# A change to a kernel

A Trainium2 kernel in Tile for eight cores. Each change is traced through the code before it is run; then its result is given, and at the end why.

## The inputs

From the reference program:

~~~python
D_MODEL = 2048
BATCH = 1
SEQ = 256
DEPTH = 2
HEAD_DIM = 128
N_Q_HEADS = 8
N_KV_HEADS = 2
GQA_GROUP = N_Q_HEADS // N_KV_HEADS
N_MEM_HEADS = 4
MEM_TOKENS = 256
SGU_GROUPS = 4
SGU_CHUNK = 128
Q_BLOCK = 128
GRID_W = 64
ROPE_THETA = 10000.0
N_BRANCH = 3
EPS = 1e-6
D_FF = -(-8 * D_MODEL // (3 * 256)) * 256
SGU_WIDTH = SGU_GROUPS * HEAD_DIM
Q_WIDTH = N_Q_HEADS * HEAD_DIM
KV_WIDTH = N_KV_HEADS * HEAD_DIM
MEM_WIDTH = N_MEM_HEADS * HEAD_DIM
GATE_WIDTH = N_BRANCH * D_MODEL
IN_WIDTH = 2 * SGU_WIDTH + Q_WIDTH + 2 * KV_WIDTH + MEM_WIDTH + GATE_WIDTH
SPLIT_IDX = [2 * SGU_WIDTH,
             2 * SGU_WIDTH + Q_WIDTH,
             2 * SGU_WIDTH + Q_WIDTH + KV_WIDTH,
             2 * SGU_WIDTH + Q_WIDTH + 2 * KV_WIDTH,
             2 * SGU_WIDTH + Q_WIDTH + 2 * KV_WIDTH + MEM_WIDTH]
kernel_name = "hybrid_gated_sgu_gqa_memxattn_encoder"
_drawn_inputs = setup_float32
def setup_float32(seed: int = 0) -> dict:
    key = jax.random.key(0)
    ks = jax.random.split(key, 24)
    f32 = jnp.float32
    def nrm(k, shape, fan_in):
        return jax.random.normal(k, shape, f32) * (fan_in ** -0.5)
    def gain(k, shape):
        return 1.0 + 0.05 * jax.random.normal(k, shape, f32)
    L = DEPTH
    return {
        "x": jax.random.normal(ks[0], (BATCH, SEQ, D_MODEL), f32),
        "mem": jax.random.normal(ks[1], (BATCH, MEM_TOKENS, D_MODEL), f32),
        "norm_mix": gain(ks[2], (L, D_MODEL)),
        "w_in": nrm(ks[3], (L, D_MODEL, IN_WIDTH), D_MODEL),
        "gate_b": 0.01 * jax.random.normal(ks[4], (L, N_BRANCH, D_MODEL), f32),
        "sgu_norm": gain(ks[5], (L, HEAD_DIM)),
        "sgu_w": nrm(ks[6], (L, SGU_GROUPS, SGU_CHUNK, SGU_CHUNK), SGU_CHUNK),
        "sgu_b": 1.0 + 0.05 * jax.random.normal(ks[7], (L, SGU_GROUPS, SGU_CHUNK), f32),
        "q_norm": gain(ks[8], (L, HEAD_DIM)),
        "k_norm": gain(ks[9], (L, HEAD_DIM)),
        "mem_norm": gain(ks[10], (L, D_MODEL)),
        "w_mem_kv": nrm(ks[11], (L, D_MODEL, 2 * MEM_WIDTH), D_MODEL),
        "mq_norm": gain(ks[12], (L, HEAD_DIM)),
        "mk_norm": gain(ks[13], (L, HEAD_DIM)),
        "w_br_sgu": nrm(ks[14], (L, SGU_WIDTH, D_MODEL), SGU_WIDTH),
        "w_br_attn": nrm(ks[15], (L, Q_WIDTH, D_MODEL), Q_WIDTH),
        "w_br_mem": nrm(ks[16], (L, MEM_WIDTH, D_MODEL), MEM_WIDTH),
        "w_out": nrm(ks[17], (L, D_MODEL, D_MODEL), D_MODEL),
        "norm_ffn": gain(ks[18], (L, D_MODEL)),
        "w_gate_up": nrm(ks[19], (L, D_MODEL, 2 * D_FF), D_MODEL),
        "w_down": nrm(ks[20], (L, D_FF, D_MODEL), D_FF),
    }
def setup_float32(seed=0):
    import zlib
    import numpy as np
    out = dict(_drawn_inputs(seed))
    spreads = {}
    factors = {'gate_b': 8.0,
     'q_norm': 8.0,
     'k_norm': 8.0,
     'mem_norm': 8.0,
     'mq_norm': 8.0,
     'mk_norm': 8.0}
    for name, (base, spread) in spreads.items():
        noise = np.random.default_rng([zlib.crc32(name.encode()), seed]).standard_normal(out[name].shape)
        drawn = base * np.exp(spread * noise) if base else spread * noise
        out[name] = __import__('jax').numpy.asarray(drawn.astype(out[name].dtype))
    for name, factor in factors.items():
        out[name] = (out[name] * factor).astype(out[name].dtype)
    return out
def setup_inputs():
    return {k: jnp.asarray(v).astype(jnp.bfloat16) for k, v in setup_float32(0).items()}
~~~

## The kernel

This version passes the check below.

~~~python
import numpy as np
import concourse.bass as bass
from concourse import mybir
BF = mybir.dt.bfloat16
F16 = mybir.dt.float16
F32 = mybir.dt.float32
ACT = mybir.ActivationFunctionType
ALU = mybir.AluOpType
AX = mybir.AxisListType
ET = mybir.EngineType
ALL = [list(range(8))]
EPS = 1e-6
D = 2048
FS = 704
def input_shard_spec():
    a = ("core_a", "core_b", "hbm")
    return {
        "gate_b": (None, None, a),
        "norm_ffn": (None, a),
        "w_out": (None, None, a),
        "w_down": (None, a, None),
        "w_br_sgu": (None, None, a),
        "w_br_attn": (None, None, a),
        "w_br_mem": (None, None, a),
    }
def rope_consts():
    half = 64
    inv = 10000.0 ** (-np.arange(0, half, 2, dtype=np.float32) / half)
    t = np.arange(256)
    ar = (t // 64).astype(np.float32)[:, None] * inv[None, :]
    ac = (t % 64).astype(np.float32)[:, None] * inv[None, :]
    c = np.concatenate([np.cos(ar), np.cos(ar), np.cos(ac), np.cos(ac)], 1)
    s = np.concatenate([-np.sin(ar), np.sin(ar), -np.sin(ac), np.sin(ac)], 1)
    o = np.stack([c, s], 0).reshape(2, 2, 128, 128).transpose(2, 0, 1, 3)
    return np.ascontiguousarray(o.astype(np.float32))
def kernel(tc, ins, outs):
    from contextlib import ExitStack
    with ExitStack() as es:
        _body(es, tc, ins, outs)
def _body(es, tc, ins, outs):
    nc = tc.nc
    out = outs[0]
    pid = nc.partition_id()
    V, S, P, T, SP = nc.vector, nc.scalar, nc.gpsimd, nc.tensor, nc.sync
    pool = es.enter_context(tc.sbuf_pool(name="sb", bufs=1))
    wp = es.enter_context(tc.sbuf_pool(name="w", bufs=1))
    tp = es.enter_context(tc.sbuf_pool(name="tmp", bufs=2))
    pp = es.enter_context(tc.psum_pool(name="ps", bufs=8))
    def ps(shape, dt=F32):
        return pp.tile(shape, dt, name="ps", tag="ps")
    def sb(shape, dt, name, bufs=None, tag=None):
        kw = {"name": name}
        if tag:
            kw["tag"] = tag
        if bufs:
            kw["bufs"] = bufs
        return tp.tile(shape, dt, **kw)
    xg = pool.tile([128, 2, 8, 256], F16, name="xg")
    x1g = pool.tile([128, 2, 8, 256], F16, name="x1g")
    yg = pool.tile([128, 2, 8, 256], F16, name="yg")
    bg = pool.tile([128, 2, 8, 256], F16, name="bg")
    rb = [pool.tile([128, 8, 256], BF, name=f"rb{b}") for b in range(2)]
    g1 = pool.tile([128, 8, 2, 130], F16, name="g1")
    gm0 = pool.tile([128, 8, 2, 64], F32, name="gm")
    gm = [gm0, gm0]
    sg1 = pool.tile([128, 8, 2], F32, name="sg1")
    sg2 = pool.tile([128, 8, 2], F32, name="sg2")
    res = pool.tile([128, 2, 256], F32, name="res")
    ygb = yg[:].bitcast(BF)
    ident = pool.tile([128, 128], BF, name="ident")
    identh = pool.tile([128, 128], F16, name="identh")
    identf = pool.tile([128, 128], F32, name="identf")
    onesf = pool.tile([128, 128], F32, name="onesf")
    onesb = pool.tile([128, 2], BF, name="onesb")
    vecs = pool.tile([52, 128], BF, name="vecs")
    vec0 = pool.tile([16, 128], BF, name="vec0")
    vt = pool.tile([128, 68], F32, name="vt")
    rope = sb([128, 2, 2, 128], F32, "rope", bufs=1, tag="ape")
    shared = [xg[:], x1g[:], yg[:], bg[:], rb[0][:], rb[1][:], g1[:], gm0[:],
              sg1[:], sg2[:]]
    cc = es.enter_context(tc.collective(replica_groups=ALL, shared_outs=shared, sems=32))
    sem_i = [0]
    tick = pool.tile([1, 1], F32, name="tick")
    def bcast(dst, src, pattern, kind="repeat"):
        s = cc.sems[sem_i[0]]
        sem_i[0] += 1
        inc = cc.remote_dma_broadcast_einops(dst, src, remote_sem=s, **{kind: pattern})
        cc.wait_inc(s, inc, acquire=[dst])
    es.enter_context(tc.manual_schedule(engines={ET.PE, ET.SP, ET.DVE, ET.Activation, ET.Pool}))
    wq = []
    hold = []
    def sync_dep(a, b, why):
        tc.add_manual_dep(a.ins, b.ins.name,
                          mybir.DependencyInfo(mybir.DependencyClass.Sync, mybir.DependencyReason.DATA), reason=why)
    def wdma(dst, src):
        d = SP.dma_start(out=dst, in_=src)
        if len(wq) >= 3:
            sync_dep(d, wq[-3], "dma window")
        while hold:
            sync_dep(d, hold.pop(), "exchange first")
        wq.append(d)
        return d
    W = {}
    def load_small(l):
        wi = ins["w_in"][l].rearrange("(r b p) n -> p b r n", b=2, p=128)
        W["s", l] = []
        for b in range(2):
            t = wp.tile([128, 8, 384], BF, name=f"ws{b}")
            for o, c0, n in ((0, 0, 64), (64, 512, 64), (128, 1024, 128), (256, 2048, 64), (320, 2560, 64)):
                wdma(t[:, :, o:o + n], wi[:, b, :, bass.ds(pid * n + c0, n)])
            W["s", l].append(t)
    def load_mem(l):
        wm = ins["w_mem_kv"][l].rearrange("(k p) n -> p k n", p=128)
        t = wp.tile([128, 16, 128], BF, name="wm")
        wdma(t[:, :, 0:64], wm[:, :, bass.ds(pid * 64, 64)])
        wdma(t[:, :, 64:128], wm[:, :, bass.ds(pid * 64 + 512, 64)])
        W["m", l] = t
    def load_gates(l):
        wi = ins["w_in"][l].rearrange("(r b p) n -> p b r n", b=2, p=128)
        for b in range(2):
            for br in range(3):
                t = wp.tile([128, 8, 256], BF, name="wg", tag="wbig", bufs=8)
                wdma(t[:], wi[:, b, :, bass.ds(pid * 256 + 3072 + br * 2048, 256)])
                W["g", l, b, br] = t
    def load_br(l):
        t = wp.tile([128, 8, 256], BF, name="wbsm")
        wdma(t[0:64], ins["w_br_sgu"][l].rearrange("(r p) n -> p r n", p=64))
        wdma(t[64:128], ins["w_br_mem"][l].rearrange("(r p) n -> p r n", p=64))
        W["bsm", l] = t
        t = wp.tile([128, 8, 256], BF, name="wba")
        wdma(t[:], ins["w_br_attn"][l].rearrange("(r p) n -> p r n", p=128))
        W["ba", l] = t
    def load_out(l):
        wo = ins["w_out"][l].rearrange("(r b p) n -> p b r n", b=2, p=128)
        for b in range(2):
            t = wp.tile([128, 8, 256], BF, name=f"wo{b}")
            wdma(t[:], wo[:, b])
            W["o", l, b] = t
    def load_gu(l, pieces):
        wu = ins["w_gate_up"][l].rearrange("(r b p) n -> p b r n", b=2, p=128)
        for i in pieces:
            b, h = i // 4, i % 4
            if True:
                t = wp.tile([128, 2, 2, FS], BF, name="wu", tag="wbig", bufs=8)
                for ab in range(2):
                    wdma(t[:, :, ab, :], wu[:, b, 2 * h:2 * h + 2, bass.ds(pid * FS + ab * 5632, FS)])
                W["u", l, b, h] = t
    def load_down(l):
        for j in range(6):
            n = 128 if j < 5 else 64
            t = wp.tile([n, 2048], BF, name=f"wd{j}")
            wdma(t[:], ins["w_down"][l][j * 128:j * 128 + n])
            W["d", l, j] = t
    xs = [x1g[:, c].rearrange("p r t -> p (r t)").bitcast(BF) for c in range(2)]
    ms = [rb[c][:].rearrange("p r t -> p (r t)") for c in range(2)]
    xown = sb([128, 2, 256], BF, "xown", bufs=1, tag="ysb")
    xr = ins["x"].rearrange("b (c p) d -> p (b c) d", p=128)
    mr = ins["mem"].rearrange("b (c p) d -> p (b c) d", p=128)
    SP.dma_start(out=vec0[:], in_=ins["norm_mix"][0].rearrange("(k p) -> k p", p=128))
    wdma(xs[0], xr[:, 0])
    wdma(xs[1], xr[:, 1])
    S.dma_start(out=vecs[0:32], in_=ins["mem_norm"].rearrange("l (k p) -> (l k) p", p=128))
    S.dma_start(out=vecs[32:34], in_=ins["norm_mix"][1][bass.ds(pid * 256, 256)].rearrange("(k p) -> k p", p=128))
    S.dma_start(out=vecs[34:38], in_=ins["norm_ffn"].rearrange("l (k p) -> (l k) p", p=128))
    S.dma_start(out=vecs[38:50], in_=ins["gate_b"].rearrange("l x (k p) -> (l x k) p", p=128))
    S.dma_start(out=vecs[50:52], in_=ins["sgu_b"][:, bass.ds(pid // 2, 1), :].rearrange("l o p -> (l o) p"))
    rc = nc.inline_tensor(rope_consts(), name="ropeconst")
    S.dma_start(out=rope[:], in_=rc[:, :, :, :])
    gq = sb([128, 4, 2, 128], BF, "gq", bufs=1, tag="mpe")
    gsg = pool.tile([128, 2, 64], BF, name="gsg")
    for i, nm in enumerate(("q_norm", "k_norm", "mq_norm", "mk_norm")):
        P.dma_start(out=gq[:, i], in_=ins[nm][:, :].partition_broadcast(128))
    P.dma_start(out=gsg[:],
                in_=ins["sgu_norm"][:, bass.ds((pid % 2) * 64, 64)].partition_broadcast(128))
    swr = sb([128, 2, 128], BF, "swr", bufs=1, tag="vsel")
    P.dma_start(out=swr[:], in_=ins["sgu_w"][:, bass.ds(pid // 2, 1), :, :].rearrange("l o p q -> p (l o) q"))
    load_small(0)
    SP.dma_start(out=xown[:], in_=ins["x"][:, :, bass.ds(pid * 256, 256)].rearrange("b (c p) d -> p (b c) d", p=128))
    wdma(ms[0], mr[:, 0])
    wdma(ms[1], mr[:, 1])
    mhalf = pool.tile([128, 2], F32, name="mhalf")
    V.memset(mhalf[:], -0.5)
    V.memset(onesf[:], 1.0)
    V.memset(onesb[:], 1.0)
    P.memset(identf[:], 0.0)
    P.affine_select(out=identf[:], in_=identf[:], compare_op=ALU.not_equal, fill=1.0, base=0,
                    pattern=[[-1, 128]], channel_multiplier=1)
    V.tensor_copy(ident[:], identf[:])
    V.tensor_copy(identh[:], identf[:])
    mh6 = pool.tile([128, 6], F32, name="mh6")
    V.memset(mh6[:], -0.5)
    def rstd_from(dst, ss, n, m=1.0):
        w = dst.shape[-1]
        P.tensor_scalar(dst, ss, m / n, EPS * m, ALU.mult, ALU.add)
        P.tensor_tensor(dst, dst, mh6[:, 0:w], ALU.pow)
    pv0 = ps([128, 1024], BF)
    T.transpose(pv0[:, 0:16], vec0[:], ident[0:16, 0:16])
    V.tensor_copy(vt[:, 0:16], pv0[:, 0:16])
    gl = sb([128, 1], F32, "gl", bufs=1)
    def act_table(fn):
        S.activation(gl[:], mhalf[:, 0:1], fn)
    act_table(ACT.Gelu)
    junk = yg[:, 0].rearrange("p r t -> p (r t)")
    ssq = pool.tile([128, 2], F32, name="ssq")
    rs = pool.tile([128, 2], F32, name="rs")
    for c in range(2):
        S.activation(junk, xs[c], ACT.Square, accum_out=ssq[:, c:c + 1])
    rstd_from(rs[:], ssq[:], D)
    for k4 in range(4):
        t = ps([128, 4, 256], BF)
        for j in range(4):
            for c in range(2):
                T.transpose(t[:, j, c * 128:(c + 1) * 128], xs[c][:, (k4 * 4 + j) * 128:(k4 * 4 + j + 1) * 128], ident[:])
        for j in range(4):
            k = k4 * 4 + j
            if j < 3:
                V.tensor_scalar(xg[:, k % 2, k // 2, :], t[:, j, :], vt[:, k:k + 1], None, ALU.mult)
            else:
                S.activation(xg[:, k % 2, k // 2, :], t[:, j, :], ACT.Copy, scale=vt[:, k:k + 1])
    tabs = [pool.tile([128, 4, 2, 128], F16, name=f"tab{l}") for l in range(2)]
    gmm = pool.tile([128, 2, 128], F32, name="gmm")
    gsf = pool.tile([128, 2, 64], F32, name="gsf")
    swT = pool.tile([128, 2, 128], BF, name="swT")
    def late_prep():
        pv = ps([128, 1024], BF)
        T.transpose(pv[:, 0:52], vecs[:], ident[0:52, 0:52])
        V.tensor_copy(vt[:, 16:68], pv[:, 0:52])
        t = ps([128, 4, 256], BF)
        for b in range(2):
            for c in range(2):
                T.transpose(t[:, b, c * 128:(c + 1) * 128], xown[:, c, b * 128:(b + 1) * 128], ident[:])
        V.tensor_copy(res[:], t[:, 0:2, :])
        t = ps([128, 1024], BF)
        for l in range(2):
            T.transpose(t[:, l * 128:(l + 1) * 128], swr[:, l, :], ident[:])
        V.tensor_copy(swT[:], t[:, 0:256].rearrange("p (l q) -> p l q", l=2))
        rope_tabs(P, 1)
        V.tensor_scalar(gsf[:], gsg[:], 128 ** 0.5, None, ALU.mult)
        P.tensor_tensor(gmm[:], gq[:, 2], gq[:, 3], ALU.mult)
    def rope_tabs(E, l):
        tab = tabs[l]
        for i in range(2):
            g = gq[:, i, l, :]
            gb = g.unsqueeze(1).broadcast_to([128, 2, 128])
            E.tensor_tensor(tab[:, 2 * i], rope[:, 0], gb, ALU.mult)
            gv = g.rearrange("p (h s d) -> p h s d", h=2, s=2)
            for c in range(2):
                tv = tab[:, 2 * i + 1, c, :].rearrange("p (h s d) -> p h s d", h=2, s=2)
                rv = rope[:, 1, c, :].rearrange("p (h s d) -> p h s d", h=2, s=2)
                for x in range(2):
                    E.tensor_tensor(tv[:, :, x, :], rv[:, :, x, :], gv[:, :, 1 - x, :], ALU.mult)
    memT = pool.tile([128, 16, 256], BF, name="memT")
    mssq = pool.tile([128, 2], F32, name="mssq")
    rsm = pool.tile([128, 2], F32, name="rsm")
    def mem_prep():
        for c in range(2):
            S.activation(junk, ms[c], ACT.Square, accum_out=mssq[:, c:c + 1])
        rstd_from(rsm[:], mssq[:], D)
        for k4 in range(4):
            t = ps([128, 4, 256], BF)
            for j in range(4):
                for c in range(2):
                    T.transpose(t[:, j, c * 128:(c + 1) * 128], ms[c][:, (k4 * 4 + j) * 128:(k4 * 4 + j + 1) * 128], ident[:])
            if k4 % 2:
                V.tensor_copy(memT[:, k4 * 4:k4 * 4 + 4, :], t[:])
            else:
                S.activation(memT[:, k4 * 4:k4 * 4 + 4, :], t[:], ACT.Copy)
    MK = {}
    def mem_scale(E, l):
        wm = W["m", l]
        for h in range(2):
            k = slice(h * 8, h * 8 + 8)
            E.tensor_tensor(wm[:, k, :].bitcast(F16), wm[:, k, :],
                            vt[:, 16 + 16 * l + 8 * h:24 + 16 * l + 8 * h].unsqueeze(2).broadcast_to([128, 8, 128]), ALU.mult)
    def mem_kv(l):
        wms = W["m", l][:].bitcast(F16)
        t = ps([128, 2, 128])
        for c in range(2):
            for k in range(16):
                T.matmul(t[:, c, :], memT[:, k, c * 128:(c + 1) * 128], wms[:, k, :], start=(k == 0), stop=(k == 15))
        mks = pool.tile([128, 2, 64], F32, name="mks")
        mvo = pool.tile([128, 2, 64], F16, name=f"mvo{l}")
        for c in range(2):
            V.tensor_scalar(mks[:, c, :], t[:, c, 0:64], rsm[:, c:c + 1], None, ALU.mult)
        for c in range(2):
            V.tensor_scalar(mvo[:, c, :], t[:, c, 64:128], rsm[:, c:c + 1], None, ALU.mult)
        MK[l] = mvo
        return mks
    def mk_send(l, mks):
        bcast(gm[l][:], mks[:], "R p c d -> S p R c d")
    def mk_prep(l):
        mksel = sb([128, 2, 128], F32, "mksel", bufs=1)
        V.tensor_copy(mksel[:].rearrange("p c (r d) -> p r c d", r=2), gm[l][:, bass.ds((pid // 2) * 2, 2), :, :])
        st = sb([128, 2], F32, "mkst")
        jk = sb([128, 128], BF, "jk")
        for c in range(2):
            S.activation(jk[:], mksel[:, c, :], ACT.Square, accum_out=st[:, c:c + 1])
        rstd_from(st[:], st[:], 128)
        mkn = sb([128, 2, 128], F32, "mkn", bufs=1)
        for c in range(2):
            V.scalar_tensor_tensor(mkn[:, c, :], mksel[:, c, :], st[:, c:c + 1], gmm[:, l, :], ALU.mult, ALU.mult)
        t = ps([128, 512], F32)
        for c in range(2):
            T.transpose(t[:, c * 128:(c + 1) * 128], mkn[:, c, :], identf[:])
        mkT = sb([128, 2, 256], F16, "mkT", bufs=1)
        V.tensor_copy(mkT[:, 0, :], t[:, 0:256])
        V.tensor_tensor(mkT[:, 1, :], t[:, 0:256], mkT[:, 0, :], ALU.subtract)
        return mkT
    def make_rsbc(rs_):
        t = ps([128, 2, 128])
        for c in range(2):
            dg = sb([128, 128], F32, "dg", bufs=2)
            V.tensor_scalar(dg[:], identf[:], rs_[:, c:c + 1], None, ALU.mult)
            T.matmul(t[:, c, :], onesf[:], dg[:], start=True, stop=True)
        o = sb([128, 256], F32, "rsbc")
        S.activation(o[:], t[:].rearrange("p c t -> p (c t)"), ACT.Copy)
        return o
    def softmax_exp(scores, scale, pref):
        mx = sb([128, 2], F32, pref + "mx")
        V.reduce_max(mx[:], scores[:], axis=AX.X)
        nb = sb([128, 2], F32, pref + "nb")
        V.scalar_tensor_tensor(nb[:], mx[:], -1.0, scale, ALU.mult, ALU.mult)
        pe = sb([128, 2, 256], F16, pref + "pe", bufs=1)
        sm = sb([128, 2], F32, pref + "sm")
        for c in range(2):
            S.activation(pe[:, c, :], scores[:, c, :], ACT.Exp, bias=nb[:, c:c + 1], scale=scale[:, c:c + 1],
                         accum_out=sm[:, c:c + 1])
        return pe, sm
    def softmax_T(pe, sm, pref):
        rc_ = sb([128, 2], F32, pref + "rc")
        V.reciprocal(rc_[:], sm[:])
        dg = sb([128, 2, 128], F16, "dgs", bufs=2)
        for c in range(2):
            V.tensor_scalar(dg[:, c, :], identh[:], rc_[:, c:c + 1], None, ALU.mult)
        t = ps([128, 2, 256])
        for c in range(2):
            for kc in range(2):
                T.matmul(t[:, kc, c * 128:(c + 1) * 128], pe[:, c, kc * 128:(kc + 1) * 128], dg[:, c, :],
                         start=True, stop=True)
        pt = sb([128, 2, 256], F16, pref + "pt", bufs=1)
        S.activation(pt[:, 0, :], t[:, 0, :], ACT.Copy)
        V.tensor_copy(pt[:, 1, :], t[:, 1, :])
        return pt
    def layer(l, rs, chunk, mk_pre=None, mk_pre2=None):
        tab = tabs[l]
        psg = {}
        gq_ = []
        def gate_mm(b):
            for br in range(3):
                for R in range(8):
                    for blk in range(2):
                        def f(b=b, br=br, R=R, blk=blk):
                            if br not in psg:
                                psg[br] = ps([128, 2, 256])
                            T.matmul(psg[br][:, blk, :], W["g", l, b, br][:, R, blk * 128:(blk + 1) * 128],
                                     xg[:, b, R, :], start=(b == 0 and R == 0 and blk == 0),
                                     stop=(b == 1 and R == 7 and blk == 1))
                        yield f
        def pump(n):
            for _ in range(n):
                if gq_:
                    gq_.pop(0)()
        psA = [ps([128, 384]) for _ in range(2)]
        def small(b):
            for c in range(2):
                for R in range(8):
                    T.matmul(psA[c][:], xg[:, b, R, c * 128:(c + 1) * 128], W["s", l][b][:, R, :],
                             start=(b == 0 and R == 0), stop=(b == 1 and R == 7))
        r2 = lambda x: x[:].rearrange("p c (r d) -> p r c d", r=2)
        qv = lambda x: x.rearrange("p c (h s d) -> p (c h) s d", h=2, s=2)
        def rope_ops(dst, z, ti, pref):
            ra = sb([128, 2, 128], F16, "ra", bufs=2)
            rb_ = sb([128, 2, 128], F16, "rbt", bufs=2)
            V.tensor_tensor(ra[:], z[:], tab[:, ti], ALU.mult)
            for i in range(2):
                V.tensor_tensor(qv(rb_[:])[:, :, i, :], qv(z[:])[:, :, 1 - i, :], qv(tab[:, ti + 1])[:, :, i, :], ALU.mult)
            V.tensor_tensor(dst[:], ra[:], rb_[:], ALU.add)
        gq_.extend(gate_mm(0))
        gq_.extend(gate_mm(1))
        if l == 0:
            small(0)
            small(1)
            rsb = rs
        else:
            small(0)
            rsb = rs()
            pump(16)
            mkT = mk_prep(l)
            small(1)
        send = sb([128, 2, 130], F16, "send", bufs=1)
        uv = sb([128, 2, 128], F16, "uv", bufs=1)
        vss = sb([128, 2], F32, "vss", bufs=1)
        jk = sb([128, 128], BF, "jk")
        for c in range(2):
            S.activation(uv[:, c, :], psA[c][:, 0:128], ACT.Gelu, scale=rsb[:, c:c + 1])
            V.tensor_scalar(send[:, c, 0:128], psA[c][:, 256:384], rsb[:, c:c + 1], None, ALU.mult)
        for c in range(2):
            S.activation(jk[:, 0:64], uv[:, c, 64:128], ACT.Square, accum_out=vss[:, c:c + 1])
        V.tensor_copy(send[:, :, 128:129].bitcast(BF), vss[:].unsqueeze(2))
        V.tensor_tensor(send[:, :, 129:130].bitcast(BF), vss[:].unsqueeze(2), send[:, :, 128:129].bitcast(BF), ALU.subtract)
        bcast(g1[:], send[:], "R p c d -> S p R c d")
        chunk("g1")
        zq = sb([128, 2, 128], F16, "zq", bufs=1)
        qss = sb([128, 2], F32, "qss", bufs=1)
        for c in range(2):
            S.activation(zq[:, c, :], psA[c][:, 128:256], ACT.Copy, scale=rsb[:, c:c + 1])
        for c in range(2):
            S.activation(jk[:], psA[c][:, 128:256], ACT.Square, scale=rsb[:, c:c + 1], accum_out=qss[:, c:c + 1])
        qr = sb([128, 2, 128], F16, "qr", bufs=1)
        rope_ops(qr, zq, 0, "q")
        qs = sb([128, 2], F32, "qs", bufs=1)
        rstd_from(qs[:], qss[:], 128)
        act_table(ACT.Exp)
        if l == 0:
            mk_pre()
        else:
            pump(40)
        t = ps([128, 1024], F16)
        for c in range(2):
            T.transpose(t[:, c * 128:(c + 1) * 128], qr[:, c, :], identh[:])
        qT = sb([128, 256], F16, "qT", bufs=1)
        S.activation(qT[:], t[:, 0:256], ACT.Copy)
        rsbc = make_rsbc(rsb)
        if l == 1:
            pump(12)
        else:
            mk_pre2()
            pump(4)
        ksel = sb([128, 2, 128], F16, "ksel", bufs=1)
        vsel = sb([128, 2, 128], F16, "vsel", bufs=1)
        qsel = sb([128, 2, 128], F16, "qsel", bufs=1)
        ss6 = sb([128, 6], F32, "ss6", bufs=1)
        V.tensor_copy(r2(ksel), g1[:, bass.ds((pid // 4) * 2, 2), :, 0:64])
        V.tensor_copy(r2(qsel), g1[:, bass.ds((pid // 2) * 2, 2), :, 64:128])
        V.tensor_reduce(ss6[:, 4:6], g1[:, bass.ds((pid // 2) * 2, 2), :, 128:130].bitcast(BF).rearrange("p r c n -> p c r n"),
                        axis=AX.XY, op=ALU.add)
        for c in range(2):
            S.activation(jk[:], ksel[:, c, :], ACT.Square, accum_out=ss6[:, c:c + 1])
        rstd_from(ss6[:, 0:2], ss6[:, 0:2], 128, 128.0)
        for c in range(2):
            S.activation(jk[:], qsel[:, c, :], ACT.Square, accum_out=ss6[:, 2 + c:3 + c])
        rstd_from(ss6[:, 2:6], ss6[:, 2:6], 128, 128.0)
        P.tensor_copy(r2(vsel), g1[:, bass.ds((pid // 4) * 2 + 4, 2), :, 0:64])
        kst, mst, sst = ss6[:, 0:2], ss6[:, 2:4], ss6[:, 4:6]
        t = ps([128, 1024], F16)
        for c in range(2):
            T.transpose(t[:, c * 128:(c + 1) * 128], qsel[:, c, :], identh[:])
        mqT = sb([128, 256], F16, "mqT", bufs=1)
        S.activation(mqT[:], t[:, 0:256], ACT.Copy)
        kr = sb([128, 2, 128], F16, "kr", bufs=1)
        rope_ops(kr, ksel, 2, "k")
        pump(10)
        dk = sb([128, 2, 128], F16, "dgs", bufs=2)
        for c in range(2):
            V.tensor_scalar(dk[:, c, :], identh[:], kst[:, c:c + 1], None, ALU.mult)
        t = ps([128, 2, 128])
        for c in range(2):
            T.matmul(t[:, c, :], kr[:, c, :], dk[:, c, :], start=True, stop=True)
        kT = sb([128, 256], F16, "kT", bufs=1)
        V.tensor_copy(kT[:], t[:].rearrange("p c t -> p (c t)"))
        if l == 0:
            mkT = mk_prep(l)
        smc = ps([128, 2, 256])
        def smc_mm(i):
            for c in range(2):
                T.matmul(smc[:, c, :], mqT[:, c * 128:(c + 1) * 128], mkT[:, i, :], start=(c == 0 and i == 0),
                         stop=(c == 1 and i == 1))
        if l == 1:
            smc_mm(0)
            smc_mm(1)
        pump(2)
        sc = ps([128, 2, 256])
        for c in range(2):
            T.matmul(sc[:, c, :], qT[:, c * 128:(c + 1) * 128], kT[:], start=True, stop=True)
        pea, sma = softmax_exp(sc, qs[:], "a")
        if l == 0:
            smc_mm(0)
            smc_mm(1)
        pem, smm = softmax_exp(smc, mst, "m")
        vh = sb([128, 2, 64], F16, "vh", bufs=1)
        for c in range(2):
            V.scalar_tensor_tensor(vh[:, c, :], uv[:, c, 64:128], sst[:, c:c + 1], gsf[:, l, :], ALU.mult, ALU.mult)
        pump(8)
        pta = softmax_T(pea, sma, "a")
        ysb = sb([128, 2, 256], F16, "ysb", bufs=1)
        t2 = ps([128, 2, 64])
        for c in range(2):
            T.matmul(t2[:, c, :], swT[:, l, :], vh[:, c, :], start=True, stop=True)
        pump(2)
        t = ps([128, 256])
        for kc in range(2):
            T.matmul(t[:], vsel[:, kc, :], pta[:, kc, :], start=(kc == 0), stop=(kc == 1))
        S.activation(ysb[:, 0, :], t[:], ACT.Copy)
        bcast(bg[:, 0], ysb[:, 0, :], "R p t -> S p R t")
        ptm = softmax_T(pem, smm, "m")
        ysg = sb([128, 2, 64], F16, "ysg", bufs=1)
        for c in range(2):
            V.scalar_tensor_tensor(ysg[:, c, :], t2[:, c, :], vt[:, 66 + l:67 + l], uv[:, c, 0:64], ALU.add, ALU.mult)
        t = ps([128, 1024], F16)
        for c in range(2):
            T.transpose(t[0:64, c * 128:(c + 1) * 128], ysg[:, c, :], identh[:])
        V.tensor_copy(ysb[0:64, 1, :], t[0:64, 0:256])
        t = ps([128, 256])
        for kc in range(2):
            T.matmul(t[64:128, :], MK[l][:, kc, :], ptm[:, kc, :], start=(kc == 0), stop=(kc == 1))
        S.activation(ysb[64:128, 1, :], t[64:128, :], ACT.Copy)
        bcast(bg[:, 1], ysb[:, 1, :], "R p t -> S p R t")
        chunk("bg")
        pump(96)
        gt = {}
        hb = sb([128, 6], F32, "hb", bufs=1)
        V.tensor_single_scalar(hb[:], vt[:, 54 + 6 * l:60 + 6 * l], 0.5, ALU.mult)
        for br in (1, 0, 2):
            tt = sb([128, 2, 256], F16, "gtt", bufs=2)
            V.tensor_tensor(tt[:], psg[br][:], rsbc[:].unsqueeze(1).broadcast_to([128, 2, 256]), ALU.mult)
            g = sb([128, 2, 256], F16, f"gt{br}", bufs=1)
            for blk in range(2):
                S.activation(g[:, blk, :], tt[:, blk, :], ACT.Tanh, bias=hb[:, 2 * br + blk:2 * br + blk + 1], scale=0.5)
            gt[br] = g
        ysend = sb([128, 2, 256], F16, "ysend", bufs=1)
        for blk in range(2):
            pa = ps([128, 256])
            psg_ = ps([128, 256])
            pm_ = ps([128, 256])
            cs = slice(blk * 128, (blk + 1) * 128)
            for R in range(8):
                T.matmul(pa[:], W["ba", l][:, R, cs], bg[:, 0, R, :], start=(R == 0), stop=(R == 7))
            for R in range(8):
                T.matmul(psg_[:], W["bsm", l][0:64, R, cs], bg[0:64, 1, R, :], start=(R == 0), stop=(R == 7))
                T.matmul(pm_[:], W["bsm", l][64:128, R, cs], bg[64:128, 1, R, :], start=(R == 0), stop=(R == 7))
            ta = sb([128, 256], F16, "ta", bufs=6, tag="f1")
            tb = sb([128, 256], F16, "tb", bufs=6, tag="f1")
            td = sb([128, 256], F16, "td", bufs=6, tag="f1")
            V.scalar_tensor_tensor(ta[:], gt[1][:, blk, :], 1.0, pa[:], ALU.add, ALU.mult)
            V.scalar_tensor_tensor(tb[:], gt[0][:, blk, :], 1.0, psg_[:], ALU.add, ALU.mult)
            V.tensor_tensor(ta[:], ta[:], tb[:], ALU.add)
            V.scalar_tensor_tensor(td[:], gt[2][:, blk, :], 1.0, pm_[:], ALU.add, ALU.mult)
            V.tensor_tensor(ysend[:, blk, :], ta[:], td[:], ALU.add)
            bcast(yg[:, blk], ysend[:, blk, :], "R p t -> S p R t")
        chunk("yg")
        po = [ps([128, 256]) for _ in range(2)]
        x1s = sb([128, 2, 256], F16, "x1s", bufs=1, tag="xsd")
        sq = sb([128, 2, 256], BF, "sq", bufs=1, tag="sqd")
        for blk in range(2):
            for R in range(8):
                T.matmul(po[blk][:], W["o", l, 0][:, R, blk * 128:(blk + 1) * 128], yg[:, 0, R, :], start=(R == 0), stop=False)
        for blk in range(2):
            for R in range(8):
                T.matmul(po[blk][:], W["o", l, 1][:, R, blk * 128:(blk + 1) * 128], yg[:, 1, R, :], start=False, stop=(R == 7))
            V.scalar_tensor_tensor(res[:, blk, :], po[blk][:], 0.5, res[:, blk, :], ALU.mult, ALU.add)
            V.tensor_scalar(x1s[:, blk, :], res[:, blk, :], vt[:, 50 + 2 * l + blk:51 + 2 * l + blk], None, ALU.mult)
            bcast(x1g[:, blk], x1s[:, blk, :], "R p t -> S p R t")
            S.activation(sq[:, blk, :], res[:, blk, :], ACT.Square)
        chunk("x1")
        return sq
    def stat_bcast(sq, dst):
        t = ps([128, 2, 2])
        for c in range(2):
            for blk in range(2):
                T.matmul(t[:, c, 0:1], sq[:, blk, c * 128:(c + 1) * 128], onesb[:, 0:1], start=(blk == 0), stop=(blk == 1))
        st = sb([128, 2], F32, "stt")
        V.tensor_copy(st[:], t[:, :, 0])
        bcast(dst[:], st[:], "R p c -> S p R c")
    def stat_rs(src):
        r = sb([128, 2], F32, "rstot")
        V.tensor_reduce(r[:], src[:].rearrange("p r c -> p c r"), axis=AX.X, op=ALU.add)
        rstd_from(r[:], r[:], D)
        return r
    def ffn(l, sq, chunk):
        pairs = [ps([128, 2, 256]) for _ in range(5)]
        tail = ps([128, 256])
        def gu(j, b, R):
            w = W["u", l, b, R // 2][:, R % 2]
            kw = dict(start=(b == 0 and R == 0), stop=(b == 1 and R == 7))
            if j < 5:
                for ab in range(2):
                    T.matmul(pairs[j][:, ab, :], w[:, ab, j * 128:(j + 1) * 128], x1g[:, b, R, :],
                             start=(b == 0 and R == 0 and ab == 0), stop=(b == 1 and R == 7 and ab == 1))
            else:
                for ab in range(2):
                    T.matmul(tail[ab * 64:ab * 64 + 64, :], w[:, ab, 640:704], x1g[:, b, R, :], **kw)
        for h in range(4):
            for j in range(6):
                for R in range(2 * h, 2 * h + 2):
                    gu(j, 0, R)
            if h == 0:
                stat_bcast(sq, sg1)
                rs1 = stat_rs(sg1)
            if h == 2:
                rb1 = make_rsbc(rs1)
        hs = {}
        for j in (5, 0, 1, 2, 3, 4):
            for R in range(8):
                gu(j, 1, R)
            n = 128 if j < 5 else 64
            pa = pairs[j][:, 0, :] if j < 5 else tail[0:64, :]
            pb = pairs[j][:, 1, :] if j < 5 else tail[64:128, :]
            t1 = sb([128, 256], F16, "t1", bufs=6, tag="f1")
            th = sb([128, 256], F16, "th", bufs=6, tag="f1")
            t2 = sb([128, 256], F16, "t2", bufs=6, tag="f1")
            h = sb([128, 256], BF, f"h{j}", bufs=1)
            V.tensor_tensor(t1[0:n], pa, rb1[0:n], ALU.mult)
            S.activation(th[0:n], t1[0:n], ACT.Tanh, scale=0.5)
            V.scalar_tensor_tensor(t2[0:n], pb, 0.5, rb1[0:n] if j < 5 else rb1[64:128], ALU.mult, ALU.mult)
            V.scalar_tensor_tensor(t1[0:n], th[0:n], 1.0, t1[0:n], ALU.add, ALU.mult)
            (V if j >= 3 and j < 5 else P).tensor_tensor(h[0:n], t1[0:n], t2[0:n], ALU.mult)
            hs[j] = h
        x2s = sb([128, 2, 256], F16 if l == 0 else BF, "x2s", bufs=1, tag="xsd")
        sq2 = sb([128, 2, 256], BF, "sq2", bufs=1, tag="sqd")
        def down(b, Rps):
            ts = {Rp: ps([128, 2, 256]) for Rp in Rps}
            parts = [((5, 0, 1, 2, 3, 4),)] if len(Rps) == 1 else [((5, 0, 1, 2),), ((3, 4),)]
            for (js,) in parts:
                for Rp in Rps:
                    for i in range(2):
                        d0 = (4 * Rp + 2 * i + b) * 128
                        for j in js:
                            n = 128 if j < 5 else 64
                            T.matmul(ts[Rp][:, i, :], W["d", l, j][0:n, d0:d0 + 128], hs[j][0:n, :],
                                     start=(j == 5 and i == 0), stop=(j == 4 and i == 1))
                    if js[-1] == 4:
                        if Rp % 2:
                            V.tensor_copy(ygb[:, b, 2 * Rp:2 * Rp + 2, :], ts[Rp][:])
                        else:
                            S.activation(ygb[:, b, 2 * Rp:2 * Rp + 2, :], ts[Rp][:], ACT.Copy)
        def fold(b):
            if l == 0:
                t = ps([128, 256])
                for R in range(8):
                    T.matmul(t[:], ident[:], rb[b][:, R, :], start=(R == 0), stop=(R == 7))
                V.tensor_tensor(res[:, b, :], t[:], res[:, b, :], ALU.add)
                V.tensor_scalar(x2s[:, b, :], res[:, b, :], vt[:, 48 + b:49 + b], None, ALU.mult)
                bcast(xg[:, b], x2s[:, b, :], "R p t -> S p R t")
                S.activation(sq2[:, b, :], res[:, b, :], ACT.Square)
                return
            t = ps([128, 2, 128])
            for c in range(2):
                cs = slice(c * 128, (c + 1) * 128)
                T.matmul(t[:, c, :], res[:, b, cs], identf[:], start=(c == 0), stop=False)
            for c in range(2):
                cs = slice(c * 128, (c + 1) * 128)
                for R in range(8):
                    T.matmul(t[:, c, :], rb[b][:, R, cs], ident[:], start=False, stop=(R == 7 and c == 1))
            fin = x2s[:, b, :].rearrange("p (c d) -> p c d", c=2)
            V.tensor_copy(fin, t[:])
            fv = xg[:, b].bitcast(BF).rearrange("p r (c d) -> p r c d", c=2)
            bcast(fv, fin, "R p c d -> S p R c d")
            ov = out[0].rearrange("(c p) (r b d) -> b c p r d", p=128, b=2, d=128)
            for c in range(2):
                SP.dma_start(out=ov[b, c], in_=fv[:, :, c, :])
        if l == 0:
            act_table(ACT.Gelu)
        down(0, (0, 1))
        down(0, (2,))
        down(0, (3,))
        bcast(rb[0][:], ygb[:, 0], "R p S t -> S p R t", kind="rearrange")
        chunk("a0")
        for Rp in range(3):
            down(1, (Rp,))
        fold(0)
        chunk("f0")
        down(1, (3,))
        bcast(rb[1][:], ygb[:, 1], "R p S t -> S p R t", kind="rearrange")
        chunk("a1")
        fold(1)
        chunk("f1")
        return sq2
    rope_tabs(V, 0)
    def mk0():
        late_prep()
        mem_prep()
    def mk0b():
        mem_scale(V, 0)
        mk_send(0, mem_kv(0))
    mk1 = []
    def chunk0(w):
        hold.append(P.memset(tick[:], 0.0))
        if w == "g1":
            load_mem(0)
            load_gates(0)
            load_br(0)
        elif w == "bg":
            load_out(0)
            load_gu(0, [0])
        elif w == "yg":
            load_gu(0, [1])
        elif w == "x1":
            load_gu(0, range(2, 8))
            load_down(0)
            load_small(1)
            load_mem(1)
            load_gates(1)
        elif w == "a0":
            mem_scale(P, 1)
        elif w == "a1":
            mk1.append(mem_kv(1))
        elif w == "f1":
            load_br(1)
            load_out(1)
    def chunk1(w):
        hold.append(P.memset(tick[:], 0.0))
        if w == "g1":
            load_gu(1, [0, 1])
            load_down(1)
        elif w == "bg":
            load_gu(1, [2])
        elif w == "yg":
            load_gu(1, [3])
        elif w == "x1":
            load_gu(1, range(4, 8))
    sq = layer(0, rs, chunk0, mk0, mk0b)
    sq2 = ffn(0, sq, chunk0)
    def rs_l1():
        stat_bcast(sq2, sg2)
        mk_send(1, mk1[0])
        return stat_rs(sg2)
    sq = layer(1, rs_l1, chunk1)
    ffn(1, sq, chunk1)
~~~

## The check

Each version is built for the chip and then run in the instruction-level simulator with its race detector on. The run must end, and the outputs must be finite and agree with the reference within bounds. A version can fail by a data race, a semaphore race, a deadlock, NaN or inf, wrong values, a read of memory that it has not written, or a refusal by the build. The simulator fills memory that was never written with NaN and refuses most reads of bytes that still belong to an earlier tile. Tile gives a tile its slot at its first write; tiles of one tag take their slots in the order in which the code first writes them, while other ready work may be reordered; a deadlock over slots is found when the kernel is built. The race detector takes semaphore waits and drains, with what follows from them, as order. Queue order serves between TensorE's matmuls and transposes, except in the row-tile case below; on another engine it does not order a compute instruction's write after an earlier compute instruction's read, whatever the distance. It also counts as data races, when nothing orders them, two engines on one PSUM bank and 32-partition quadrant, reads included; two matmuls from different row tiles of one tiling mode into one bank and quadrant; and two Pool instructions in which different Q7 cores both read or both write the same 16 partitions, the cores being counted from each operand's start partition. A wait on an engine's compute instruction covers its earlier compute instructions. Most reads of SBUF or PSUM bytes last written under another tensor's name are refused, padding included.

## Change 1, to the kernel above

~~~diff
--- before.py
+++ after.py
@@ -106,7 +106,7 @@
         W["s", l] = []
         for b in range(2):
             t = wp.tile([128, 8, 384], BF, name=f"ws{b}")
-            for o, c0, n in ((0, 0, 64), (64, 512, 64), (128, 1024, 128), (256, 2048, 64), (320, 2560, 64)):
+            for o, c0, n in ((128, 1024, 128), (0, 0, 64), (64, 512, 64), (256, 2048, 64), (320, 2560, 64)):
                 wdma(t[:, :, o:o + n], wi[:, b, :, bass.ds(pid * n + c0, n)])
             W["s", l].append(t)
     def load_mem(l):
@@ -115,10 +115,11 @@
         wdma(t[:, :, 0:64], wm[:, :, bass.ds(pid * 64, 64)])
         wdma(t[:, :, 64:128], wm[:, :, bass.ds(pid * 64 + 512, 64)])
         W["m", l] = t
-    def load_gates(l):
+    def load_gates(l, pieces=range(6)):
         wi = ins["w_in"][l].rearrange("(r b p) n -> p b r n", b=2, p=128)
-        for b in range(2):
-            for br in range(3):
+        for i in pieces:
+            b, br = i // 3, i % 3
+            if True:
                 t = wp.tile([128, 8, 256], BF, name="wg", tag="wbig", bufs=8)
                 wdma(t[:], wi[:, b, :, bass.ds(pid * 256 + 3072 + br * 2048, 256)])
                 W["g", l, b, br] = t
@@ -253,9 +254,6 @@
     mssq = pool.tile([128, 2], F32, name="mssq")
     rsm = pool.tile([128, 2], F32, name="rsm")
     def mem_prep():
-        for c in range(2):
-            S.activation(junk, ms[c], ACT.Square, accum_out=mssq[:, c:c + 1])
-        rstd_from(rsm[:], mssq[:], D)
         for k4 in range(4):
             t = ps([128, 4, 256], BF)
             for j in range(4):
@@ -265,10 +263,15 @@
                 V.tensor_copy(memT[:, k4 * 4:k4 * 4 + 4, :], t[:])
             else:
                 S.activation(memT[:, k4 * 4:k4 * 4 + 4, :], t[:], ACT.Copy)
+    def mem_stats():
+        for c in range(2):
+            S.activation(junk, ms[c], ACT.Square, accum_out=mssq[:, c:c + 1])
+    def mem_rstd():
+        rstd_from(rsm[:], mssq[:], D)
     MK = {}
-    def mem_scale(E, l):
+    def mem_scale(E, l, hs=(0, 1)):
         wm = W["m", l]
-        for h in range(2):
+        for h in hs:
             k = slice(h * 8, h * 8 + 8)
             E.tensor_tensor(wm[:, k, :].bitcast(F16), wm[:, k, :],
                             vt[:, 16 + 16 * l + 8 * h:24 + 16 * l + 8 * h].unsqueeze(2).broadcast_to([128, 8, 128]), ALU.mult)
@@ -341,7 +344,7 @@
         S.activation(pt[:, 0, :], t[:, 0, :], ACT.Copy)
         V.tensor_copy(pt[:, 1, :], t[:, 1, :])
         return pt
-    def layer(l, rs, chunk, mk_pre=None, mk_pre2=None):
+    def layer(l, rs, chunk):
         tab = tabs[l]
         psg = {}
         gq_ = []
@@ -361,11 +364,14 @@
                 if gq_:
                     gq_.pop(0)()
         psA = [ps([128, 384]) for _ in range(2)]
-        def small(b):
-            for c in range(2):
-                for R in range(8):
-                    T.matmul(psA[c][:], xg[:, b, R, c * 128:(c + 1) * 128], W["s", l][b][:, R, :],
-                             start=(b == 0 and R == 0), stop=(b == 1 and R == 7))
+        def small(b, cols=((0, 384),), hook=None):
+            for c0, c1 in cols:
+                for c in range(2):
+                    for R in range(8):
+                        T.matmul(psA[c][:, c0:c1], xg[:, b, R, c * 128:(c + 1) * 128], W["s", l][b][:, R, c0:c1],
+                                 start=(b == 0 and R == 0), stop=(b == 1 and R == 7 and c1 == 384))
+                    if c == 0 and hook:
+                        hook()
         r2 = lambda x: x[:].rearrange("p c (r d) -> p r c d", r=2)
         qv = lambda x: x.rearrange("p c (h s d) -> p (c h) s d", h=2, s=2)
         def rope_ops(dst, z, ti, pref):
@@ -379,14 +385,15 @@
         gq_.extend(gate_mm(1))
         if l == 0:
             small(0)
-            small(1)
+            late_prep()
+            small(1, ((0, 256), (256, 384)))
             rsb = rs
         else:
-            small(0)
-            rsb = rs()
+            small(0, hook=rs[0])
+            rsb = rs[1]()
             pump(16)
-            mkT = mk_prep(l)
             small(1)
+            mks = mem_kv(1)
         send = sb([128, 2, 130], F16, "send", bufs=1)
         uv = sb([128, 2, 128], F16, "uv", bufs=1)
         vss = sb([128, 2], F32, "vss", bufs=1)
@@ -399,6 +406,8 @@
         V.tensor_copy(send[:, :, 128:129].bitcast(BF), vss[:].unsqueeze(2))
         V.tensor_tensor(send[:, :, 129:130].bitcast(BF), vss[:].unsqueeze(2), send[:, :, 128:129].bitcast(BF), ALU.subtract)
         bcast(g1[:], send[:], "R p c d -> S p R c d")
+        if l == 1:
+            mk_send(1, mks)
         chunk("g1")
         zq = sb([128, 2, 128], F16, "zq", bufs=1)
         qss = sb([128, 2], F32, "qss", bufs=1)
@@ -411,21 +420,16 @@
         qs = sb([128, 2], F32, "qs", bufs=1)
         rstd_from(qs[:], qss[:], 128)
         act_table(ACT.Exp)
-        if l == 0:
-            mk_pre()
-        else:
-            pump(40)
         t = ps([128, 1024], F16)
         for c in range(2):
             T.transpose(t[:, c * 128:(c + 1) * 128], qr[:, c, :], identh[:])
         qT = sb([128, 256], F16, "qT", bufs=1)
         S.activation(qT[:], t[:, 0:256], ACT.Copy)
         rsbc = make_rsbc(rsb)
-        if l == 1:
-            pump(12)
+        if l == 0:
+            mem_prep()
         else:
-            mk_pre2()
-            pump(4)
+            pump(16)
         ksel = sb([128, 2, 128], F16, "ksel", bufs=1)
         vsel = sb([128, 2, 128], F16, "vsel", bufs=1)
         qsel = sb([128, 2, 128], F16, "qsel", bufs=1)
@@ -440,6 +444,9 @@
         for c in range(2):
             S.activation(jk[:], qsel[:, c, :], ACT.Square, accum_out=ss6[:, 2 + c:3 + c])
         rstd_from(ss6[:, 2:6], ss6[:, 2:6], 128, 128.0)
+        if l == 0:
+            mem_scale(P, 0, (1,))
+            mem_rstd()
         P.tensor_copy(r2(vsel), g1[:, bass.ds((pid // 4) * 2 + 4, 2), :, 0:64])
         kst, mst, sst = ss6[:, 0:2], ss6[:, 2:4], ss6[:, 4:6]
         t = ps([128, 1024], F16)
@@ -447,9 +454,12 @@
             T.transpose(t[:, c * 128:(c + 1) * 128], qsel[:, c, :], identh[:])
         mqT = sb([128, 256], F16, "mqT", bufs=1)
         S.activation(mqT[:], t[:, 0:256], ACT.Copy)
+        if l == 0:
+            mem_stats()
         kr = sb([128, 2, 128], F16, "kr", bufs=1)
         rope_ops(kr, ksel, 2, "k")
-        pump(10)
+        if l == 1:
+            pump(14)
         dk = sb([128, 2, 128], F16, "dgs", bufs=2)
         for c in range(2):
             V.tensor_scalar(dk[:, c, :], identh[:], kst[:, c:c + 1], None, ALU.mult)
@@ -458,25 +468,26 @@
             T.matmul(t[:, c, :], kr[:, c, :], dk[:, c, :], start=True, stop=True)
         kT = sb([128, 256], F16, "kT", bufs=1)
         V.tensor_copy(kT[:], t[:].rearrange("p c t -> p (c t)"))
+        sc = ps([128, 2, 256])
+        for c in range(2):
+            T.matmul(sc[:, c, :], qT[:, c * 128:(c + 1) * 128], kT[:], start=True, stop=True)
+        def mem_softmax():
+            mkT = mk_prep(l)
+            pump(6)
+            smc = ps([128, 2, 256])
+            for i in range(2):
+                for c in range(2):
+                    T.matmul(smc[:, c, :], mqT[:, c * 128:(c + 1) * 128], mkT[:, i, :], start=(c == 0 and i == 0),
+                             stop=(c == 1 and i == 1))
+            return softmax_exp(smc, mst, "m")
         if l == 0:
-            mkT = mk_prep(l)
-        smc = ps([128, 2, 256])
-        def smc_mm(i):
-            for c in range(2):
-                T.matmul(smc[:, c, :], mqT[:, c * 128:(c + 1) * 128], mkT[:, i, :], start=(c == 0 and i == 0),
-                         stop=(c == 1 and i == 1))
-        if l == 1:
-            smc_mm(0)
-            smc_mm(1)
-        pump(2)
-        sc = ps([128, 2, 256])
-        for c in range(2):
-            T.matmul(sc[:, c, :], qT[:, c * 128:(c + 1) * 128], kT[:], start=True, stop=True)
+            mem_scale(V, 0, (0,))
         pea, sma = softmax_exp(sc, qs[:], "a")
         if l == 0:
-            smc_mm(0)
-            smc_mm(1)
-        pem, smm = softmax_exp(smc, mst, "m")
+            mk_send(0, mem_kv(0))
+            pump(10)
+        else:
+            pem, smm = mem_softmax()
         vh = sb([128, 2, 64], F16, "vh", bufs=1)
         for c in range(2):
             V.scalar_tensor_tensor(vh[:, c, :], uv[:, c, 64:128], sst[:, c:c + 1], gsf[:, l, :], ALU.mult, ALU.mult)
@@ -492,6 +503,10 @@
             T.matmul(t[:], vsel[:, kc, :], pta[:, kc, :], start=(kc == 0), stop=(kc == 1))
         S.activation(ysb[:, 0, :], t[:], ACT.Copy)
         bcast(bg[:, 0], ysb[:, 0, :], "R p t -> S p R t")
+        if l == 0:
+            pump(10)
+            pem, smm = mem_softmax()
+            pump(14)
         ptm = softmax_T(pem, smm, "m")
         ysg = sb([128, 2, 64], F16, "ysg", bufs=1)
         for c in range(2):
@@ -666,13 +681,6 @@
         chunk("f1")
         return sq2
     rope_tabs(V, 0)
-    def mk0():
-        late_prep()
-        mem_prep()
-    def mk0b():
-        mem_scale(V, 0)
-        mk_send(0, mem_kv(0))
-    mk1 = []
     def chunk0(w):
         hold.append(P.memset(tick[:], 0.0))
         if w == "g1":
@@ -689,17 +697,18 @@
             load_down(0)
             load_small(1)
             load_mem(1)
-            load_gates(1)
         elif w == "a0":
             mem_scale(P, 1)
+            load_gates(1, [0, 1])
         elif w == "a1":
-            mk1.append(mem_kv(1))
+            load_gates(1, [2])
         elif w == "f1":
-            load_br(1)
-            load_out(1)
+            load_gates(1, [3, 4, 5])
     def chunk1(w):
         hold.append(P.memset(tick[:], 0.0))
         if w == "g1":
+            load_br(1)
+            load_out(1)
             load_gu(1, [0, 1])
             load_down(1)
         elif w == "bg":
@@ -708,11 +717,8 @@
             load_gu(1, [3])
         elif w == "x1":
             load_gu(1, range(4, 8))
-    sq = layer(0, rs, chunk0, mk0, mk0b)
+    sq = layer(0, rs, chunk0)
     sq2 = ffn(0, sq, chunk0)
-    def rs_l1():
-        stat_bcast(sq2, sg2)
-        mk_send(1, mk1[0])
-        return stat_rs(sg2)
+    rs_l1 = (lambda: stat_bcast(sq2, sg2), lambda: stat_rs(sg2))
     sq = layer(1, rs_l1, chunk1)
     ffn(1, sq, chunk1)
~~~

### Trace

1. Hunks in order.
- `load_small`: five column slices in another order, same slices, same tile `ws{b}`.
- `load_gates`: takes `pieces`, maps `i` to `b, br = i // 3, i % 3`; tag `wbig`, 8 slots.
- `mem_prep`: loses the squares and the rstd; new `mem_stats` writes `mssq`, new `mem_rstd` reads `mssq` and writes `rsm`.
- `mem_scale`: takes halves `hs`.
- `layer`: loses the `mk_pre` arguments; `small` takes column ranges and a hook on the banks of `psA`.
- Start of layer: `late_prep` between the two `small` calls at l = 0; `rs[0]` as a hook and `mem_kv(1)` at l = 1.
- `mk_send(1, mks)` after the `g1` exchange.
- `mem_prep()` after `make_rsbc`; pump counts altered.
- `mem_scale(P, 0, (1,))` and `mem_rstd()` after the ss6 rstd; `mem_stats()` after `mqT`.
- `sc` before `mkT`; new `mem_softmax`; `mem_scale(V, 0, (0,))`; `mk_send(0, mem_kv(0))` after the softmax.
- `mem_softmax` for l = 0 after the first `bg` exchange.
- Chunks: gates of layer 1 spread over a0, a1, f1; `load_br(1)` and `load_out(1)` moved to chunk1 `g1`.
- Tail: `rs_l1` becomes a pair of lambdas.

2. Are all 384 columns of `ws{b}` still written? The slices are 128:256, 0:64, 64:128, 256:320, 320:384. Together they are 0:384, each once, and the source term `pid * n + c0` travels with its slice. Closed.

3. `load_gates(0)` with the default gives i = 0 → (0,0), i = 2 → (0,2), i = 3 → (1,0), i = 5 → (1,2). These are the six earlier keys in the earlier order.

4. Does splitting `small` break the accumulation? At l = 0, `small(0)` runs columns 0:384 with start at R = 0 for each c, which clears the bits of that bank and then sets all 384 columns. `small(1, ((0, 256), (256, 384)))` has `start=(b == 0 and R == 0)` false throughout, so each range adds where the bits are set. The two `psA` tiles are separate banks. Stop comes at R = 7 with c1 = 384, and the Trainium skill's PSUM page says the last flag has no effect on the hardware. The interposed `late_prep` transposes go to other `ps` tiles, and two live tiles do not share a bank. Closed by the absence of a second start in either bank.

5. Does `late_prep` have its sources at that point? It reads `vecs`, `xown`, `swr`, `rope`, `gq` and `gsg`, all loaded by DMAs issued before the layer, and writes `vt[:, 16:68]`. It now runs before every `mem_scale`, so `vt[:, 16:48]` is ready. It takes three `ps` slots, each evacuated at once, next to the two of `psA`; that stays below 8.

6. What happens in the l = 0 middle section? Emission order, taken line by line, is: `mem_prep()` (transposes into `memT`, no statistics), `ksel`/`qsel` copies, the ss6 rstd, then

`mem_scale(P, 0, (1,))`
`mem_rstd()`
`P.tensor_copy(r2(vsel), ...)`

then the `qsel` transposes, `S.activation(mqT[:], ...)`, and only then

`mem_stats()`.

`mem_rstd` expands to `P.tensor_scalar(rsm[:], mssq[:], 1/2048, EPS, ALU.mult, ALU.add)` followed by the pow. Its input is `mssq`.

7. Question: is there any earlier writer of `mssq`? The tile is made by `mssq = pool.tile([128, 2], F32, name="mssq")`. Its only writer in the whole text is `accum_out=mssq[:, c:c + 1]`, formerly in `mem_prep` and now only in `mem_stats`. There is no memset of it. `mem_prep`, which ran before, has had those lines removed. `late_prep` does not touch it. `mem_stats` is called from exactly one place, after `mqT`, and only at l = 0.

8. Could scheduling put the squares first after all? Dependencies are taken from the order in which accesses are traced. The Pool read of `mssq` is traced first, so no read-after-write edge from the ScalarE squares to it exists. The later write becomes a write-after-read, which makes the squares wait for the Pool read. The body also runs under `manual_schedule` for all five engines, so the traced order on Pool and ScalarE is the issue order. The read therefore always precedes the write, on every core.

9. What does that read find? `mssq` sits in `pool` with bufs=1 under its own name and has had no write, so it has not even received a slot by a first write. Whether the build objects to a tile with no writer yet, or the simulator meets bytes never written and filled with NaN, the read is of memory not written. Followed further, `rsm` would be NaN, `mem_kv(0)` would scale `mks` and `mvo` by it, and NaN would reach `gm` and the scores.

10. Remaining places, briefly. `mem_scale` halves: half 1 on Pool covers k = 8..15 and half 0 on VectorE covers k = 0..7; both precede `mem_kv(0)`, and the `wm` load was issued in chunk `g1` before both. Closed.

11. `wbig` slots: gates of layer 0 take 0–5, u0 takes 6, u1 takes 7, u2–u7 take 0–5 again. Gates of layer 1 follow: pieces 0 and 1 at a0 take slots 6 and 7, whose u0 and u1 were read in the b = 0 pass; piece 2 at a1 and pieces 3–5 at f1 take 0–3, read by then. `load_gu(1, [0, 1])` takes 4 and 5, after u6 and u7. No circle appears, and `W["g", 1, ...]` exists before the first layer-1 pump.

12. `load_br(1)` and `load_out(1)` reuse single-slot tiles whose layer-0 readers come earlier, and their layer-1 readers come after chunk `g1`. `W["ba", 1]` is set before the branch matmuls.

13. Layer 1: `small(0, hook=rs[0])` calls `stat_bcast` once, after c = 0, so one exchange is sent; `rs[1]()` reads `sg2` after it. `mem_kv(1)` reads `wm` scaled at a0. `mk_send(1, mks)` precedes `mem_softmax`, which reads `gm`. The exchange count is the same as before, so 32 semaphores still serve.

14. PSUM slots in layer 0 at the late softmax: three `psg`, `t2`, and one or two transient tiles, at most 6 or 7 of 8. The pumps before `pump(96)` total 10 + 8 + 2 + 10 + 6 + 14 = 50 of 96, and the rest drains there.

15. Weighing: the only certain fault is in steps 6–9, `mem_rstd()` placed ahead of `mem_stats()`, met on every schedule. The forecast is a read of `mssq` before anything has written it; NaN downstream is the same fault seen later, and the slot bookkeeping and exchanges give nothing earlier.

Verdict before the run: it reads memory that it has not written, or goes out of bounds (chance of passing: 3 in 100).

### Result

The version read memory that it had not written, or went out of bounds.

~~~text
concourse.bass_interp.WorkerFailure: Worker process crashed during simulation: 1 (exit code 1), 2 (exit code 1), 3 (exit code 1), 4 (exit code 1), 5 (exit code 1), 6 (exit code 1), 7 (exit code 1), 8 (exit code 1)
Worker 1 raised RuntimeError: Attempt to read data for sbuf tensor mssq_254 (id: 44) accessed memory that's uninitialized
(The other workers' errors are in this exception's `raised`, and on stderr.)
~~~

## Trying a fix

Steps 6 to 9 found this fault. The message's `mssq_254` is the tile `mssq`, read uninitialized by `mem_rstd()` before `mem_stats()` fills it; workers 1 to 8 all failed. The repair moves only the `mem_rstd()` call behind `mem_stats()`, still ahead of `mem_kv(0)`.

~~~diff
--- before.py
+++ after.py
@@ -447,5 +447,4 @@
         if l == 0:
             mem_scale(P, 0, (1,))
-            mem_rstd()
         P.tensor_copy(r2(vsel), g1[:, bass.ds((pid // 4) * 2 + 4, 2), :, 0:64])
         kst, mst, sst = ss6[:, 0:2], ss6[:, 2:4], ss6[:, 4:6]
@@ -457,4 +456,5 @@
         if l == 0:
             mem_stats()
+            mem_rstd()
         kr = sb([128, 2, 128], F16, "kr", bufs=1)
         rope_ops(kr, ksel, 2, "k")
~~~

The two squares now write both columns of `mssq` before Pool reads them, and `rsm` is ready before `mem_kv(0)` reads it. No tile, slot or exchange is added. Pool now waits for ScalarE after the `vsel` copy, and ScalarE's squares need nothing from that later Pool work. The remaining risk is a second fault hidden in the moved softmax, PSUM slots or `wbig` loads; step 11 and a recount of the 8 slots show none. Chance of passing: 85 in 100.

The patched version passed the check.

The pass confirms that writing `mssq` before Pool reads it is enough in the simulator; the patched version was not run on a chip. The patch cures the fault: the rstd now depends on both squares. It gives up the place of `mem_rstd()` ahead of the `vsel` copy, and every other line of the change stays. The rest was checked only together, so no single hunk is proven alone. The code shows no second place to mend.

## Why change 1 failed

The deciding rule comes from the check's statement: a read of memory that the version has not written makes it fail. The order of the two calls is in the code, and dependencies follow the traced order, so the squares could only become a later write.

In the passing kernel `mem_prep` held both squares followed at once by `rstd_from(rsm[:], mssq[:], D)`, which protected the read.

On a chip, by the code, `rsm` would come from whatever bytes lay in `mssq`, and it multiplies `mvo`, so values would be harmed; not run.

The trace in hindsight. Steps 6 to 8 decided it and hold: the call order, the single writer of `mssq`, and the absence of any edge that could bring the squares forward. The layer 0 pumps before `pump(96)` do give 50 of 96, and the eight `wbig` slots fall as step 11 lists them.

Step 9 left open whether the build or the simulator would object; the result shows that the build went through and the simulator refused the read. The NaN chain in that step was not reached. The patched version's pass supports the closings of steps 2 to 5 and 10 to 14 for this check.

To carry over. When one helper is split into a part that writes a statistic and a part that reads it, and the two calls are placed separately, find the writers of that tile and confirm that, in the code's order, every byte that is read has been written before the read.
